# A change to a kernel

A Trainium2 kernel in raw Bass. Each change is traced through the code before it is run; then its result is given, and at the end why.

## The inputs

From the reference program:

~~~python
D_MODEL = 1024
BATCH = 1
SEQ = 2048
DEPTH = 1
DEC_BATCH = 1
DEC_SEQ = 64
PAST_LEN = 2048
CHUNK = 64
WINDOW = 128
WIN_CHUNKS = WINDOW // CHUNK
SWA_ROWS = min(WINDOW, PAST_LEN)
HEAD_DIM = 64
N_HEADS_A = D_MODEL // HEAD_DIM
N_KV_A = N_HEADS_A // 4
Q_PER_KV = N_HEADS_A // N_KV_A
D_ATTN = N_HEADS_A * HEAD_DIM
D_KV = N_KV_A * HEAD_DIM
D_SSD = D_MODEL
SSD_HEAD_DIM = 64
N_HEADS_B = D_SSD // SSD_HEAD_DIM
N_GROUPS = 2
HEADS_PER_GROUP = N_HEADS_B // N_GROUPS
D_STATE = 128
CONV_W = 4
D_CONV = D_SSD + 2 * N_GROUPS * D_STATE
SSD_CHUNK = 64
N_BUCKETS = 32
MAX_DISTANCE = 128
EPS = 1e-6
NEG_INF = -1e30
SPLITS = (D_ATTN, D_KV, D_KV, D_ATTN, D_CONV, D_SSD, N_HEADS_B, D_MODEL, D_MODEL)
D_IN = 2 * D_ATTN + 2 * D_KV + D_CONV + D_SSD + N_HEADS_B + 2 * D_MODEL
kernel_name = 'hybrid_swa_sink_ssd_streaming_step'
_drawn_inputs = setup_inputs
def setup_inputs(seed: int = 0) -> dict:
    key = jax.random.key(seed)
    ks = jax.random.split(key, 24)
    def nrm(k, shape, s=1.0):
        return s * jax.random.normal(k, shape, jnp.float32)
    dt0 = jnp.exp(jax.random.uniform(ks[14], (DEPTH, N_HEADS_B), jnp.float32, math.log(1e-3), math.log(1e-1)))
    return {
        'x_prompt': nrm(ks[0], (BATCH, SEQ, D_MODEL)),
        'x_sample': nrm(ks[1], (DEC_BATCH, DEC_SEQ, D_MODEL)),
        'cache_k': nrm(ks[2], (DEPTH, DEC_BATCH, SWA_ROWS, N_KV_A, HEAD_DIM)),
        'cache_v': nrm(ks[3], (DEPTH, DEC_BATCH, SWA_ROWS, N_KV_A, HEAD_DIM)),
        'state_conv': nrm(ks[4], (DEPTH, DEC_BATCH, CONV_W - 1, D_CONV)),
        'state_ssm': nrm(ks[5], (DEPTH, DEC_BATCH, N_HEADS_B, SSD_HEAD_DIM, D_STATE), 0.3),
        'rel_table': nrm(ks[6], (N_BUCKETS, N_HEADS_A), 0.5),
        'norm_w': 1.0 + nrm(ks[7], (DEPTH, D_MODEL), 0.1),
        'w_in': nrm(ks[8], (DEPTH, D_MODEL, D_IN), D_MODEL ** -0.5),
        'q_norm_w': 1.0 + nrm(ks[9], (DEPTH, HEAD_DIM), 0.1),
        'k_norm_w': 1.0 + nrm(ks[10], (DEPTH, HEAD_DIM), 0.1),
        'sinks': nrm(ks[11], (DEPTH, N_HEADS_A), 0.5),
        'conv_w': nrm(ks[12], (DEPTH, CONV_W, D_CONV), CONV_W ** -0.5),
        'conv_b': nrm(ks[13], (DEPTH, D_CONV), 0.02),
        'dt_bias': dt0 + jnp.log(-jnp.expm1(-dt0)),
        'a_log': jnp.log(jax.random.uniform(ks[15], (DEPTH, N_HEADS_B), jnp.float32, 1.0, 16.0)),
        'd_skip': 1.0 + nrm(ks[16], (DEPTH, N_HEADS_B), 0.1),
        'ssd_norm_w': 1.0 + nrm(ks[17], (DEPTH, D_SSD), 0.1),
        'w_o_attn': nrm(ks[18], (DEPTH, D_ATTN, D_MODEL), D_ATTN ** -0.5),
        'w_o_ssd': nrm(ks[19], (DEPTH, D_SSD, D_MODEL), D_SSD ** -0.5),
        'w_out': nrm(ks[20], (DEPTH, D_MODEL, D_MODEL), D_MODEL ** -0.5),
    }
def setup_inputs(seed=0):
    import zlib
    import numpy as np
    out = dict(_drawn_inputs(seed))
    spreads = {}
    factors = {'rel_table': 2.927, 'q_norm_w': 8.0, 'sinks': 64.0}
    for name, (base, spread) in spreads.items():
        noise = np.random.default_rng([zlib.crc32(name.encode()), seed]).standard_normal(out[name].shape)
        drawn = base * np.exp(spread * noise) if base else spread * noise
        out[name] = __import__('jax').numpy.asarray(drawn.astype(out[name].dtype))
    for name, factor in factors.items():
        out[name] = (out[name] * factor).astype(out[name].dtype)
    return out
~~~

## The kernel

This version passes the check below. Parts that the changes do not touch are left out, as marked.

~~~python
from contextlib import ExitStack
import numpy as np
import concourse.bass as bass
from concourse import mybir
FP32 = mybir.dt.float32
F32R = mybir.dt.float32r
ALU = mybir.AluOpType
ACT = mybir.ActivationFunctionType
AX = mybir.AxisListType
P = 128
D = 1024
KT = D // P
SEQ = 2048
SAMPLE = 64
TOK = SEQ + SAMPLE
CHUNK = 64
HEAD = 64
NKV = 4
NH = 16
PAIRS = NH // 2
NSTATE = 128
NCONV = 1536
TAPS = 4
UNITS = 5
BLOCK = 424
BANK = 512
TILES = SEQ // P
EPS = 1e-6
NEG = -1e30
T_Q, T_K, T_V, T_ZA, T_XBC, T_ZB, T_DT, T_GA, T_GB = 0, 8, 10, 12, 20, 32, 40, 41, 49
# ... lines 31 to 36 left out
def pieces():
    cut = [(*block_cols(b), b) for b in range(UNITS - 1)]
    last = (UNITS - 1) * BLOCK
    return cut + [(last, SEQ - last, UNITS - 1), (SEQ, SAMPLE, UNITS - 1)]
def spread(ap, n):
    return ap.unsqueeze(2).to_broadcast([ap.shape[0], ap.shape[1], n])
def split_matmul(pe, out, hi, lo, whi, wlo, first, last, more=False):
    pe.matmul(out, hi, whi, start=first, stop=False, skip_group_check=more)
    pe.matmul(out, hi, wlo, start=False, stop=False, skip_group_check=more)
    return pe.matmul(out, lo, whi, start=False, stop=last, skip_group_check=more)
ARENA = 12256
PARTS = {
# ... lines 49 to 55 stand in the diff
    "o_b11": (0, 4 * 512), "o_b12": (2048, 4 * 512), "o_b22": (4160, 4 * 512), "o_b21": (6208, 4 * 512),
    "o_rows": (8256, D), "part": (9440, 2 * 4 * 352), "s_feat0": (9440, 20 * P), "s_norm": (12000, KT), "s_d": (12008, KT),
    "o_rows1": (9440, D), "o_rows2": (10464, D), "o_rows3": (11488, 4 * P),
}
def arena(io, name, pattern=None, **sizes):
    at, n = PARTS[name]
    v = io.arena[:, at:at + n]
    return v if pattern is None else v.rearrange("p (" + pattern + ") -> p " + pattern, **sizes)
def project_inputs(nc, io):
    io.stack = ExitStack()
    io.arena = io.stack.enter_context(nc.sbuf_tensor("arena", [P, ARENA], FP32))
    io.sems = {n: nc.alloc_semaphore(name=n) for n in (
# ... lines 68 to 70 left out
    with ctx:
        def sb(name, shape, dt=FP32):
            return ctx.enter_context(nc.sbuf_tensor(name, shape, dt))
        def pb(name, shape):
            return ctx.enter_context(nc.psum_tensor(name, shape, FP32))
# ... lines 76 to 78 left out
        PASSES, NB, XR = 3, 352, 88
# ... lines 80 to 85 left out
        NREL = io.bucket_onehot.shape[1]
# ... lines 87 to 108 left out
        half = sb("half", [P, 1])
# ... lines 110 to 157 left out
        params = sem("params")
# ... lines 159 to 196 left out
        LAST = PAIR_COUNT - 1
# ... lines 198 to 288 left out
        def _(sp):
# ... lines 290 to 301 left out
            def store(n):
# ... lines 303 to 308 left out
                sp.dma_start(io.proj[T:T + 2, :, p * PW:(p + 1) * PW].rearrange("t p n -> p t n"),
                             row[:, n % 2, :, :]).then_inc(stored[n % 2] if n < ALL - 1 else io.sems["last_stored"], 16)
            def store_sums(n):
                p, i = divmod(n, PAIR_COUNT)
                sp.wait_ge(sums_kept, Q_PAIRS * p + i + 1)
                for f in range(2):
                    for side in range(2):
                        r = 32 * (2 * f + side)
                        c = p * PW + side * NB
                        sp.dma_start(io.q_sums[4 * i + 2 * f:4 * i + 2 * f + 2, c:c + NB],
# ... lines 319 to 357 stand in the diff
                    .then_inc(io.sems[f"a_w_loaded{q}"], 16)
            load_x(0)
# ... lines 360 to 376 left out
            sp.dma_start(dt_bias[:, :], io.dt_bias.partition_broadcast(P)).then_inc(dt_params, 16)
            sp.dma_start(a_exp[:, :], io.a_log.partition_broadcast(P)).then_inc(dt_params, 16)
# ... lines 379 to 553 left out
            def normalise(g):
                act.wait_ge(rstd_ready, g + 1)
                after(act, xt_ready, 2 * g - 2)
                act.activation(xs_buffer(g)[0:XR, :], x_buffer(g)[0:XR, :], ACT.Copy, scale=stat[0:XR, g % 4, 2:3])\
                    .then_inc(xs_ready, 1)
# ... lines 559 to 586 left out
                def high(j):
                    m = n - 1 if j == 4 else n
                    if 0 <= m and m + 1 < ALL:
                        split_hi(m + 1, j)
                    if 0 <= m and m % PAIR_COUNT == LAST and m + 1 < ALL:
                        h_high(m // PAIR_COUNT + 1, j)
# ... lines 593 to 635 left out
        def _(dve):
# ... lines 637 to 642 left out
            def normalise(g):
                dve.wait_ge(rstd_ready, g + 1)
                after(dve, xt_ready, 2 * g - 2 if g < XT else 2 * g)
                dve.tensor_scalar(xs_buffer(g)[0:XR, :], x_buffer(g)[0:XR, :], stat[0:XR, g % 4, 2:3], None,
                                  ALU.mult).then_inc(xs_ready, 1)
# ... lines 648 to 670 left out
            def low(n, j):
                if n < ALL:
                    dve.wait_ge(whi_ready, products_to(n, j))
                    dve.tensor_tensor(wl[:, j], left(n, j), wh[:, j].bitcast(FP32), ALU.subtract).then_inc(wlo_ready, 1)
# ... lines 675 to 810 left out
            dve.wait_ge(params, 16 * (2 * TAPS))
            for n in range(ALL):
                p, i = divmod(n, PAIR_COUNT)
                turn = p + 1 < PASSES and i == LAST
# ... lines 815 to 818 left out
                if p == PASSES - 1 and i == 16:
# ... lines 820 to 826 stand in the diff
                    add_dt(0)
# ... lines 828 to 831 left out
                if n:
                    low(n, 4)
# ... lines 834 to 994 left out
def after(eng, sem, count):
    if not (isinstance(count, int) and count <= 0):
        eng.wait_ge(sem, count)
def arrived(m, slot, dmas=1):
    return 8 * dmas * (m + 2 - slot)
# ... lines 1000 to 1004 left out
class TokenTile:
    def __init__(self, m):
        self.sample = isinstance(m, int) and m == TILES
        self.col = m * P
        self.n = SAMPLE if self.sample else P
        self.chunks = self.n // CHUNK
def load_split_weights(w_dram, raw, w_hi, w_lo, loaded, hi_ready, lo_ready):
# ... lines 1012 to 1017 left out
    def high(act, q):
        act.wait_ge(loaded[q % SLOTS], 16 * (q // SLOTS + 1))
        act.activation(w_hi[:, :, q * QUARTER:(q + 1) * QUARTER], raw[q % SLOTS], ACT.Copy).then_inc(hi_ready, 1)
    def low(eng, q):
        eng.wait_ge(hi_ready, q + 1)
        eng.wait_ge(loaded[q % SLOTS], 16 * (q // SLOTS + 1))
        eng.tensor_tensor(w_lo[:, :, q * QUARTER:(q + 1) * QUARTER], raw[q % SLOTS],
                          w_hi[:, :, q * QUARTER:(q + 1) * QUARTER].bitcast(FP32), ALU.subtract)\
            .then_inc(lo_ready, 1)
    return load, high, low
def attend(nc, io):
    ctx = ExitStack()
    with ctx:
        def sb(name, shape, dt=FP32):
            return ctx.enter_context(nc.sbuf_tensor("a_" + name, shape, dt))
        def pb(name, shape):
            return ctx.enter_context(nc.psum_tensor("a_" + name, shape, FP32))
        def sem(name):
            return io.semaphores.enter_context(nc.semaphore("a_" + name))
# ... lines 1037 to 1043 stand in the diff
        z = sb("z", [P, 2, PAIRS, P])
        gate_t = sb("gate_t", [P, 2, PAIRS, P])
# ... lines 1046 to 1050 left out
        k_win = sb("k_win", [P, 2, NKV, P + CHUNK])
        v_win = sb("v_win", [P, 2, 2, NKV * HEAD])
        bias = arena(io, "a_bias", "t n", t=PAIRS)
        score = sb("score", [P, NKV, 2, 2, P + 2])
        prob = sb("prob", [P, NKV, 2, 2, P + 2])
        prob_n = sb("prob_n", [P, 2, 2, 2, P])
        prob_t = sb("prob_t", [P, 2, 2, 2, P])
# ... lines 1058 to 1066 left out
        q_stat = sb("q_stat", [P, 2, 2, NH])
        half = sb("half", [P, NH])
# ... lines 1069 to 1071 left out
        sink = arena(io, "a_sink")
        s_ps = pb("s_ps", [P, 2, 2, 2, P])
        pt_ps = pb("pt_ps", [P, 2, 2, P])
        pv_ps = pb("pv_ps", [P, 2, 2, P])
# ... lines 1076 to 1083 left out
        S = {n: sem(n) for n in names.split()}
        S["params"], S["bias_loaded"] = io.sems["a_params"], io.sems["a_bias_loaded"]
        w_loaded = [io.sems["a_w_loaded0"], io.sems["a_w_loaded1"], sem("w_loaded2")]
        kv_in = [io.sems["a_kv_in0"], sem("kv_in1")]
        q_in = [io.sems["a_q_in0"], sem("q_in1")]
        sums_in = [io.sems["a_sums_in0"], sem("sums_in1")]
        for n in ("s_tables_in", "s_acs_in", "s_first_state", "s_feat_in0", "s_norm_in"):
            io.sems[n] = io.semaphores.enter_context(nc.semaphore(n))
        z_in = [sem("z_in0"), sem("z_in1")]
        g_in = [sem("g_in0"), sem("g_in1")]
        branch_out = [sem("branch_out0"), sem("branch_out1")]
        load_w, high_w, low_w = load_split_weights(io.w_o_attn, w_raw, w_hi, w_lo, w_loaded,
                                                   S["w_hi_ready"], S["w_lo_ready"])
        NREL = io.bucket_onehot.shape[1]
# ... lines 1098 to 1106 left out
        def is_tile(m, tile):
            return isinstance(m, int) and m == tile
        def has_next(m):
            return not is_tile(m, TILES)
        def has_prev(m, tiles=1):
            return not (isinstance(m, int) and m < tiles)
        def feature_rows(first, n, col, cols):
            return io.proj[first:first + n, :, bass.ds(col, cols)].rearrange("t p n -> p t n")
        @block.sync
        def _(sp):
            def load_kv(m, slot):
# ... lines 1118 to 1120 left out
                lead = CHUNK if not (isinstance(m, int) and (m == 0 or t.sample)) else 0
                k_at = P - t.n
                sp.dma_start(k_raw[slot][:, :, k_at:P], feature_rows(T_K, 2, t.col, t.n)).then_inc(kv_in[slot], 16)
                sp.dma_start(v_raw[slot][:, :, CHUNK - lead:CHUNK + t.n],
                             feature_rows(T_V, 2, t.col - lead, lead + t.n)).then_inc(kv_in[slot], 16)
# ... lines 1126 to 1145 stand in the diff
                sp.dma_start(z[:, slot, :, 0:t.n], feature_rows(T_ZA, PAIRS, t.col, t.n)).then_inc(z_in[slot], 16)
            def load_g(m, slot):
                t = TokenTile(m)
                after(sp, S["branch_ready"], 2 * m - 2)
                sp.dma_start(gate_t[:, slot, :, 0:t.n], feature_rows(T_GA, PAIRS, t.col, t.n))\
                    .then_inc(g_in[slot], 16)
            def store(m, slot):
                t = TokenTile(m)
                sp.wait_ge(S["branch_ready"], 2 * m + 2)
                sp.dma_start(tile_rows(io.branch, m), branch[:, slot, :, 0:t.n])\
                    .then_inc(branch_out[slot], 16)
            load_z(0, 0)
            load_kv(1, 1)
            sp.wait_ge(S["const"], 1)
            load_sums(1, 1)
            load_w(sp, 2)
# ... lines 1162 to 1168 stand in the diff
            def refill(m, slot):
                if has_prev(m):
                    load_z(m + 1, 1 - slot)
                if not is_tile(m, TILES - 1):
                    load_kv(m + 2, slot)
                    load_sums(m + 2, slot)
                if has_prev(m, 3):
# ... lines 1176 to 1228 left out
        def _(pool):
            pool.memset(half[:, :], -0.5).then_inc(S["setup_done"], 1)
            pool.wait_ge(S["setup_done"], 1)
            def key_norms(m, slot):
                pool.wait_ge(S["k_mean"], m + 1)
                pool.tensor_tensor(k_stat[:, 2, :], k_stat[:, 1, :], half[:, 0:NKV], ALU.pow).then_inc(S["k_rstd"], 1)
            def query_norms(m, slot):
                pool.wait_ge(S["q_mean"], m + 1)
                pool.tensor_tensor(q_stat[:, slot, 1, :], q_stat[:, slot, 0, :], half[:, :], ALU.pow).then_inc(S["q_rstd"], 1)
            def normalise(m, g):
                t = TokenTile(m)
                pool.wait_ge(S["rden_r"], NKV * m + g + 1)
                after(pool, S["pt_ready"], NKV * m + g - 1)
                n = t.chunks
                r = rden[:, g, :].rearrange("p (a c) -> p a c", c=2)[:, :, 0:n]
                for a in range(2):
                    last = pool.tensor_tensor(prob_n[:, g % 2, a, 0:n, :], prob[:, g, a, 0:n, 0:P],
                                              spread(r[:, a, :], P), ALU.mult)
                last.then_inc(S["probn"], 1)
            def low(m, slot, g):
                t = TokenTile(m)
                pool.wait_ge(S["athi_ready"], NKV * m + g + 1)
                pool.tensor_tensor(at_lo[:, slot, 2 * g:2 * g + 2, 0:t.n], at[:, 2 * g:2 * g + 2, 0:t.n],
                                   at_hi[:, slot, 2 * g:2 * g + 2, 0:t.n].bitcast(FP32), ALU.subtract)\
                    .then_inc(S["atlo_ready"], 1)
            key_norms(0, 0)
# ... lines 1255 to 1273 stand in the diff
            def key_rows(m, slot):
                act.wait_ge(S["kr_ready"], m + 1)
# ... lines 1276 to 1298 left out
            def exps(m, g):
# ... lines 1300 to 1303 left out
                for a in range(2):
                    for c in range(t.chunks):
                        i = 2 * a + c
                        last = act.activation(prob[:, g, a, c, 0:P + 1], score[:, g, a, c, 0:P + 1], ACT.Exp,
                                              bias=neg_max[:, g, i:i + 1], accum_out=den[:, g, i:i + 1])
                last.then_inc(S["exped"], 1)
            def turned(m, g):
# ... lines 1311 to 1313 left out
                act.activation(prob_t[:, g % 2, :, 0:t.chunks, :], pt_ps[:, :, 0:t.chunks, :], ACT.Copy)\
                    .then_inc(S["ptcopied"], 1)
            def high(m, slot, g):
                t = TokenTile(m)
                act.wait_ge(S["at_ready"], NKV * m + g + 1)
                after(act, S["proj_done"], m - 1)
                act.activation(at_hi[:, slot, 2 * g:2 * g + 2, 0:t.n], at[:, 2 * g:2 * g + 2, 0:t.n], ACT.Copy)\
                    .then_inc(S["athi_ready"], 1)
            def out_rows(m, h):
                t = TokenTile(m)
                act.wait_ge(S["proj_done"], m + 1)
# ... lines 1325 to 1331 stand in the diff
            key_window(0, 0)
            exps(0, 0)
            def step(m, slot):
                if has_prev(m, 2):
# ... lines 1336 to 1370 stand in the diff
        @block.vector
# ... lines 1372 to 1381 stand in the diff
                dve.tensor_reduce(k_stat[:, 0, :], k_sq[:, :, :], AX.X, ALU.add).then_inc(S["k_summed"], 1)
                dve.wait_ge(S["k_summed"], m + 1)
                after(dve, S["k_rstd"], m)
                dve.tensor_scalar(k_stat[:, 1, :], k_stat[:, 0, :], 1.0 / HEAD, EPS, ALU.mult, ALU.add)\
                    .then_inc(S["k_mean"], 1)
            def key_scale(m, slot):
                t = TokenTile(m)
                lo = CHUNK if t.sample else 0
# ... lines 1390 to 1406 left out
            def query_means(m, slot):
                t = TokenTile(m)
                dve.wait_ge(S["ssq_ready"], m + 1)
                after(dve, S["scored"], NKV * (m - 1))
                n = PAIRS * t.chunks
                src, dst = x2[:, 2 * P:2 * P + n], q_stat[:, slot, 0, 0:n]
# ... lines 1413 to 1428 stand in the diff
                    dve.memset(score[:, g, :, 0, 0:CHUNK], NEG).then_inc(S["first_masked"], 1)
                    dve.wait_ge(S["first_masked"], g + 1)
                dve.tensor_reduce(neg_max[:, g, :].rearrange("p (a c) -> p a c", c=2)[:, :, 0:t.chunks],
                                  score[:, g, :, 0:t.chunks, 0:P + 1], AX.X, ALU.max, negate=True)\
                    .then_inc(S["nmax"], 1)
            def carry(m, slot):
                dve.wait_ge(S["k_win_ready"], m)
                after(dve, S["scores"], NKV * (m - 1))
                dve.tensor_copy(k_win[:, slot, :, 0:CHUNK], k_win[:, 1 - slot, :, P:P + CHUNK])\
                    .then_inc(S["k_carried"], 1)
            def recip(m, g):
# ... lines 1440 to 1442 left out
                v = [x[:, g, :].rearrange("p (a c) -> p a c", c=2)[:, :, 0:t.chunks] for x in (rden, den)]
# ... lines 1444 to 1450 stand in the diff
                dve.tensor_tensor(at[:, 2 * g:2 * g + 2, 0:t.n], pv_ps[:, g % 2, :, 0:t.n],
                                  z[:, slot, 2 * g:2 * g + 2, 0:t.n], ALU.mult).then_inc(S["at_ready"], 1)
            def branches(m, slot, h):
                t = TokenTile(m)
                if h == 0:
                    after(dve, branch_out[slot], arrived(m, slot) - 16)
                    dve.wait_ge(g_in[slot], arrived(m, slot))
                dve.wait_ge(S["rt_ready"], 2 * m + h + 1)
                dve.tensor_tensor(branch[:, slot, 4 * h:4 * h + 4, 0:t.n],
                                  x2[:, :].rearrange("p (k n) -> p k n", k=4)[:, :, 0:t.n],
                                  gate_t[:, slot, 4 * h:4 * h + 4, 0:t.n], ALU.mult).then_inc(S["branch_ready"], 1)
            key_sums(0, 0)
# ... lines 1463 to 1470 stand in the diff
            def step(m, slot):
                recip(m, 1)
# ... lines 1473 to 1479 stand in the diff
                soft(m, slot, 3)
                if has_next(m):
# ... lines 1482 to 1487 stand in the diff
                if has_next(m):
                    query_means(m + 1, 1 - slot)
# ... lines 1490 to 1497 stand in the diff
                if has_next(m):
                    soft(m + 1, 1 - slot, 0)
                if has_prev(m, 2):
                    branches(m - 2, slot, 1)
# ... lines 1502 to 1507 stand in the diff
                branches(TILES - 1, 1, h)
# ... lines 1509 to 1511 left out
        def _(pe):
            def keys_values(m, slot):
                t = TokenTile(m)
                pe.wait_ge(kv_in[slot], arrived(m, slot, 2))
# ... lines 1516 to 1520 left out
                for w in range(t.chunks):
                    for i in range(2):
                        mm = pe.transpose(x1[:, (2 * w + i) * P:(2 * w + i + 1) * P],
                                          v_raw[slot][:, i, w * CHUNK:w * CHUNK + P], ident)
                mm.then_inc(S["vt_ready"], 1)
            def keys_turned(m, slot):
                pe.wait_ge(S["k_twice_r"], m + 1)
                pe.wait_ge(S["v_ready"], m + 1)
                for g in range(NKV):
                    mm = pe.transpose(x1[:, g * P:(g + 1) * P],
# ... lines 1531 to 1553 stand in the diff
                after(pe, S["ptcopied"], NKV * m + g)
                for a in range(2):
# ... lines 1556 to 1575 stand in the diff
                    if not (isinstance(m, int) and m > TILES - 3):
# ... lines 1577 to 1601 left out
            query_sums(0, 0)
# ... lines 1603 to 1631 stand in the diff
                if has_next(m):
                    scores(m + 1, 1 - slot, 0)
# ... lines 1634 to 1643 stand in the diff
            steps(pe, step)
# ... lines 1645 to 1649 left out
def scan_states(nc, io):
    ctx = ExitStack()
    with ctx:
        def sb(name, shape, dt=FP32):
            return ctx.enter_context(nc.sbuf_tensor("s_" + name, shape, dt))
        def pb(name, shape):
            return ctx.enter_context(nc.psum_tensor("s_" + name, shape, FP32))
        def sem(name):
            return io.semaphores.enter_context(nc.semaphore("s_" + name))
        G = 2
# ... lines 1660 to 1685 left out
        rows = sb("rows", [P, 3, D])
# ... lines 1687 to 1695 left out
        half = sb("half", [P, G])
# ... lines 1697 to 1712 left out
        S = {n: sem(n) for n in names.split()}
        for n in ("tables_in", "acs_in", "first_state", "norm_in"):
            S[n] = io.sems["s_" + n]
        for n in ("o_w_loaded0", "o_w_loaded1", "o_w_loaded2", "o_rows_in0"):
            io.sems[n] = io.semaphores.enter_context(nc.semaphore(n))
# ... lines 1718 to 1733 left out
        def has_next(m):
            return not (isinstance(m, int) and m == TILES)
        def has_prev(m, tiles=1):
            return not (isinstance(m, int) and m < tiles)
# ... lines 1738 to 1829 left out
        def _(pool):
# ... lines 1831 to 1852 left out
            def gated(m, slot, g):
                t = TokenTile(m)
                pool.wait_ge(S["yx_ready"], 2 * m + g + 1)
                after(pool, S["ylo_ready"], 2 * m - 2 + g + 1)
                after(pool, S["ysq_ready"], 2 * m - 2 + g + 1)
                v = [x[:, g * GF:(g + 1) * GF].rearrange("p (k n) -> p k n", k=GT)[:, :, 0:t.n] for x in (yg, yx)]
                pool.tensor_tensor(v[0], v[1], feat[slot][:, Z0 + g * GT:Z0 + (g + 1) * GT, 0:t.n], ALU.mult)\
                    .then_inc(S["yg_ready"], 1)
            def low(m, slot, g):
                t = TokenTile(m)
                pool.wait_ge(S["yhi_ready"], 2 * m + g + 1)
                k = slice(g * GT, (g + 1) * GT)
                pool.tensor_tensor(y_lo[:, slot, k, 0:t.n],
                                   yg[:, g * GF:(g + 1) * GF].rearrange("p (k n) -> p k n", k=GT)[:, :, 0:t.n],
                                   y_hi[:, slot, k, 0:t.n].bitcast(FP32), ALU.subtract).then_inc(S["ylo_ready"], 1)
            def add_branch(m, slot, h):
# ... lines 1869 to 1871 left out
                pool.wait_ge(branch_in[slot], arrived(m, slot))
                pool.tensor_tensor(v, v, branches[slot][:, 4 * h:4 * h + 4, 0:t.n], ALU.add)\
                    .then_inc(S["merged_ready"], 1)
            def rstd(m):
# ... lines 1876 to 1878 left out
                pool.tensor_tensor(stat[0:t.n, 1, 0, :], stat[0:t.n, 0, 0, :], half[0:t.n, :], ALU.pow)\
                    .then_inc(S["rstd_ready"], 1)
            pool.wait_ge(S["tables_in"], 16)
            pool.wait_ge(S["state_turned"], 2)
            to_ends(0, 0, 0)
            to_ends(0, 0, 1)
            def step(m, slot):
                decay(m, 0)
                gated(m, slot, 0)
                if has_prev(m):
                    rstd(m - 1)
                decay(m, 1)
                if has_prev(m, 3):
                    add_branch(m - 3, 1 - slot, 1)
                gated(m, slot, 1)
# ... lines 1894 to 1908 left out
        def _(act):
            def decays(m, slot):
# ... lines 1911 to 1914 left out
                for h in range(NH):
                    if isinstance(m, int):
                        bias = acs[r, m, h:h + 1]
                    else:
                        bias = acs[r, bass.ds(m, 1), h]
                    last = act.activation(mix[r, slot, h, 0:t.n], acs_b[r, h, 0:t.n], ACT.Relu, bias=bias, scale=-1.0)
# ... lines 1921 to 1925 left out
            def first_decays(m, slot, g):
                if g == 0:
                    act.wait_ge(S["acs_in"], 16 * m + 16)
                for h in range(g * GH, (g + 1) * GH):
                    last = act.activation(mix[:, slot, h, :], acs_b[:, h, :], ACT.Relu, bias=acs[:, m, h:h + 1], scale=-1.0)
# ... lines 1931 to 1935 left out
            def decays_into(m, slot):
# ... lines 1937 to 1939 left out
                for h in range(2):
                    r = slice(h * HEAD, (h + 1) * HEAD)
                    last = act.activation(into[r, slot, :, 0:t.n],
# ... lines 1943 to 1961 left out
            def high(m, slot, g):
                t = TokenTile(m)
                v = yg[:, g * GF:(g + 1) * GF].rearrange("p (k n) -> p k n", k=GT)[:, :, 0:t.n]
                act.wait_ge(S["yg_ready"], 2 * m + g + 1)
                after(act, S["run_done"], 4 * m - 4)
                act.activation(y_hi[:, slot, g * GT:(g + 1) * GT, 0:t.n], v, ACT.Copy).then_inc(S["yhi_ready"], 1)
                after(act, S["ysum_ready"], m)
                act.activation(y_sq[:, g * GF:(g + 1) * GF].rearrange("p (k n) -> p k n", k=GT)[:, :, 0:t.n], v,
                               ACT.Square).then_inc(S["ysq_ready"], 1)
# ... lines 1971 to 2300 left out
def project_out(nc, io):
    ctx = ExitStack()
    with ctx:
        def sb(name, shape, dt=FP32):
            return ctx.enter_context(nc.sbuf_tensor("o_" + name, shape, dt))
# ... lines 2306 to 2325 left out
        sums = arena(io, "o_b22", "a k n", a=4, k=H)
# ... lines 2327 to 2330 left out
        S = {n: sem(n) for n in names.split()}
# ... lines 2332 to 2433 left out
            def high(t):
                k = TokenTile(t)
                if t == TILES:
                    act.wait_ge(S["product_ready"], product_at(PAIRS_TO - 1, 1))
                elif t > 1:
                    act.wait_ge(S["product_ready"], 2 * (t - 2) + 2)
                act.wait_ge(rows_in[t % 4], rows_at(t))
                for h in range(2):
                    act.activation(m_hi[:, left_slots(t)[h], :, 0:k.n], halves[t % 4][h][:, :, 0:k.n], ACT.Copy)\
                        .then_inc(S["hi_ready"], 1)
# ... lines 2444 to 2484 left out
            def low(t):
                k = TokenTile(t)
                for h in range(2):
                    dve.wait_ge(S["hi_ready"], (2 * t if t < TILES else 2 * PLAIN) + h + 1)
                    s = left_slots(t)[h]
                    dve.tensor_tensor(m_lo[:, s, :, 0:k.n], halves[t % 4][h][:, :, 0:k.n],
                                      m_hi[:, s, :, 0:k.n].bitcast(FP32), ALU.subtract).then_inc(S["lo_ready"], 1)
# ... lines 2492 to 2649 left out
    io = Arrays()
    io.norm_w, io.w_in = ins["norm_w"][0], ins["w_in"][0]
    io.q_norm_w, io.k_norm_w = ins["q_norm_w"][0], ins["k_norm_w"][0]
    io.sinks, io.conv_w = ins["sinks"][0], ins["conv_w"][0]
    io.conv_b, io.dt_bias = ins["conv_b"][0], ins["dt_bias"][0]
    io.a_log, io.d_skip = ins["a_log"][0], ins["d_skip"][0]
    io.ssd_norm_w, io.w_o_attn = ins["ssd_norm_w"][0], ins["w_o_attn"][0]
    io.w_o_ssd, io.w_out = ins["w_o_ssd"][0], ins["w_out"][0]
    io.x_prompt = ins["x_prompt"][0]
    io.x_sample = ins["x_sample"][0]
    io.cache_k, io.cache_v = ins["cache_k"][0, 0], ins["cache_v"][0, 0]
    io.state_conv = ins["state_conv"][0, 0]
    io.state_ssm = ins["state_ssm"][0, 0].rearrange("h d n -> (h d) n")
    io.rel_table = ins["rel_table"]
    io.bucket_onehot = ins["bucket_onehot"]
    io.y_prompt, io.y_sample = outs[0][0], outs[1][0]
    io.new_k_prompt, io.new_v_prompt = outs[2][0, 0], outs[3][0, 0]
    io.new_k_sample, io.new_v_sample = outs[6][0, 0], outs[7][0, 0]
    io.new_conv = [outs[4][0, 0], outs[8][0, 0]]
    io.new_state = [outs[5][0, 0].rearrange("h d n -> (h d) n"), outs[9][0, 0].rearrange("h d n -> (h d) n")]
    def scratch(name, shape):
        return nc.dram_tensor(name, shape, FP32, kind="Internal").ap()
    io.proj = scratch("proj", [NT, P, TOK])
    io.q_sums = scratch("q_sums", [NH, TOK])
    io.rel_dram = scratch("rel_dram", [NH, CHUNK, 3 * CHUNK])
    io.branch = scratch("branch_rows", [TOK, D])
    io.acs_dram = scratch("acs_dram", [NH, TOK])
    io.dt_tables = scratch("dt_tables", [P, 5 * (TILES + 1) * NH])
    io.merged = scratch("merged_rows", [TOK, D])
    io.first_semaphores = []
# ... lines 2680 to 2700 left out
~~~

## The check

Each version is built for the chip and then run in the instruction-level simulator with its race detector on. The run must end, and the outputs must be finite and agree with the reference within bounds. A version can fail by a data race, a semaphore race, a deadlock, NaN or inf, wrong values, a read of memory that it has not written, or a refusal by the build. The simulator fills memory that was never written with NaN and refuses most reads of bytes that still belong to an earlier tile.

## Change 1, to the kernel above

~~~diff
--- before.py
+++ after.py
@@ -49,7 +49,7 @@
     "hraw": (0, 4 * 4 * 352), "xbuf": (5632, 3 * D), "q_keep": (8704, 352), "w_dt": (9056, KT * 32), "ident": (9312, P),
     "a_w0": (0, KT * 256), "a_w1": (2048, KT * 256), "a_w2": (9440, KT * 256), "a_k_raw": (4728, 2 * P), "a_v_raw": (4984, 2 * (P + CHUNK)),
     "a_q_sums": (5368, P), "a_kw": (5496, HEAD), "a_qw": (5560, HEAD), "a_sink": (5624, PAIRS),
-    "a_bias": (5632, PAIRS * P), "a_q_diag": (6656, PAIRS * 2 * P),
+    "a_bias": (5632, PAIRS * P), "a_q": (6656, PAIRS * P),
     "a_qw8": (12016, HEAD), "a_k_rows": (4160, NKV * HEAD), "a_k_sq": (4416, NKV * HEAD), "a_k_scaled": (8704, NKV * HEAD), "a_k_raw1": (8960, 2 * P),
     "s_acs_b": (0, NH * P), "s_tables": (2048, 4 * 17 * NH), "s_xde": (3136, D), "s_mix": (4160, 2 * NH * P),
     "s_w_raw": (8256, D),
@@ -319,39 +319,40 @@
                                      q_keep[r:r + 2, :]).then_inc(sums_out, 16)
             def load_attention():
                 E = io.sems
-                sp.wait_ge(E["a_cleared"], 3)
+                sp.wait_ge(E["a_cleared"], 2)
                 sp.wait_ge(sums_out, 64 * Q_PAIRS * PASSES)
                 sp.wait_ge(rel_out, 32)
                 for s in range(2):
                     sp.wait_ge(stored[s], 16 * PAIR_COUNT)
-                heads_of = io.q_sums.rearrange("(t h) n -> t h n", h=2)
+                heads_of = io.q_sums.rearrange("(g a h) n -> h g a n", a=2, h=2)
                 sp.dma_start(arena(io, "a_k_raw", "t n", t=2), io.proj[T_K:T_K + 2, :, 0:P].rearrange("t p n -> p t n"))\
                     .then_inc(E["a_kv_in0"], 16)
                 sp.dma_start(arena(io, "a_v_raw", "t n", t=2)[:, :, CHUNK:],
                              io.proj[T_V:T_V + 2, :, 0:P].rearrange("t p n -> p t n")).then_inc(E["a_kv_in0"], 16)
                 for c in range(2):
-                    sp.dma_start(arena(io, "a_q_sums")[c * PAIRS:(c + 1) * PAIRS, :].rearrange("t (h n) -> t h n", h=2),
-                                 heads_of[:, :, c * CHUNK:(c + 1) * CHUNK]).then_inc(E["a_sums_in0"], 16)
+                    for h in range(2):
+                        r = c * PAIRS + h * NKV
+                        sp.dma_start(arena(io, "a_q_sums")[r:r + NKV, :].rearrange("g (a n) -> g a n", a=2),
+                                     heads_of[h][:, :, c * CHUNK:(c + 1) * CHUNK]).then_inc(E["a_sums_in0"], 16)
                 sp.dma_start(arena(io, "a_kw"), io.k_norm_w.partition_broadcast(P)).then_inc(E["a_params"], 16)
                 sp.dma_start(arena(io, "a_qw"), io.q_norm_w.partition_broadcast(P)).then_inc(E["a_params"], 16)
                 with nc.allow_non_contiguous_dma(reason="sixteen sinks"):
+                    for a in range(2):
+                        for h in range(2):
+                            sp.dma_start(arena(io, "a_sink")[a * CHUNK:(a + 1) * CHUNK, h * NKV:(h + 1) * NKV],
+                                         io.sinks.rearrange("(g a h) -> a h g", a=2, h=2)[a, h, :]
+                                         .partition_broadcast(CHUNK)).then_inc(E["a_params"], 16)
+                for a in range(2):
                     for h in range(2):
-                        sp.dma_start(arena(io, "a_sink")[h * HEAD:(h + 1) * HEAD, :],
-                                     io.sinks.rearrange("(t h) -> h t", h=2)[h, :].partition_broadcast(HEAD))\
-                            .then_inc(E["a_params"], 16)
-                for h in range(2):
-                    sp.dma_start(arena(io, "a_bias", "t n", t=PAIRS)[h * CHUNK:(h + 1) * CHUNK],
-                                 bass.AP(io.rel_dram.tensor, h * CHUNK * NREL + CHUNK - 1,
-                                         [[NREL - 1, CHUNK], [2 * CHUNK * NREL, PAIRS], [1, P]]))\
-                        .then_inc(E["a_bias_loaded"], 16)
+                        sp.dma_start(arena(io, "a_bias", "t n", t=PAIRS)[a * CHUNK:(a + 1) * CHUNK,
+                                                                         h * NKV:(h + 1) * NKV],
+                                     bass.AP(io.rel_dram.tensor, (2 * a + h) * CHUNK * NREL + CHUNK - 1,
+                                             [[NREL - 1, CHUNK], [4 * CHUNK * NREL, NKV], [1, P]]))\
+                            .then_inc(E["a_bias_loaded"], 16)
             def load_attention_queries():
-                diag = arena(io, "a_q_diag", "t c n", t=PAIRS, c=2)
-                for h in (1, 0):
-                    lo = h * HEAD
-                    for c in range(2):
-                        sp.dma_start(diag[lo:lo + HEAD, :, c, lo:lo + CHUNK],
-                                     io.proj[T_Q:T_Q + PAIRS, lo:lo + HEAD, c * CHUNK:(c + 1) * CHUNK]
-                                     .rearrange("t p n -> p t n")).then_inc(io.sems["a_q_in0"], 16)
+                sp.dma_start(arena(io, "a_q", "t n", t=PAIRS),
+                             io.proj[T_Q:T_Q + PAIRS, :, 0:P].rearrange("t p n -> p t n"))\
+                    .then_inc(io.sems["a_q_in0"], 16)
             def load_attention_weights(q):
                 sp.dma_start(arena(io, f"a_w{q}", "k n", k=KT),
                              io.w_o_attn.rearrange("(k p) n -> p k n", p=P)[:, :, q * 2 * P:(q + 1) * 2 * P])\
@@ -820,7 +821,6 @@
                     dve.wait_ge(tables_out, 32)
                     dve.memset(arena(io, "a_q_sums"), 0.0).then_inc(io.sems["a_cleared"], 1)
                     dve.memset(arena(io, "a_v_raw", "t n", t=2)[:, :, 0:CHUNK], 0.0).then_inc(io.sems["a_cleared"], 1)
-                    dve.memset(arena(io, "a_q_diag"), 0.0).then_inc(io.sems["a_cleared"], 1)
                 if n == 0:
                     keep_dt(0)
                 if n == 1:
@@ -1037,7 +1037,7 @@
         w_hi = sb("w_hi", [P, KT, D], F32R)
         w_lo = sb("w_lo", [P, KT, D], F32R)
         w_raw = [arena(io, f"a_w{q}", "k n", k=KT) for q in range(3)]
-        q_diag = [arena(io, "a_q_diag", "t c n", t=PAIRS, c=2), sb("q_diag", [P, PAIRS, 2, P])[:, :, :, :]]
+        q = [arena(io, "a_q", "t n", t=PAIRS), sb("q", [P, PAIRS, P])[:, :, :]]
         q_sums = [arena(io, "a_q_sums"), sb("q_sums", [P, P])[:, :]]
         k_raw = [arena(io, "a_k_raw", "t n", t=2), arena(io, "a_k_raw1", "t n", t=2)]
         v_raw = [arena(io, "a_v_raw", "t n", t=2), sb("v_raw", [P, 2, P + CHUNK])[:, :, :]]
@@ -1126,20 +1126,16 @@
             def load_q(m, slot):
                 t = TokenTile(m)
                 after(sp, S["scores"], NKV * m - NKV)
-                for h in (1, 0):
-                    lo = h * HEAD
-                    for c in range(t.chunks):
-                        q_rows = io.proj[T_Q:T_Q + PAIRS, lo:lo + HEAD, c * CHUNK:TOK]
-                        sp.dma_start(q_diag[slot][lo:lo + HEAD, :, c, lo:lo + CHUNK],
-                                     q_rows[:, :, bass.ds(t.col, CHUNK)].rearrange("t p n -> p t n"))\
-                            .then_inc(q_in[slot], 16)
+                sp.dma_start(q[slot][:, :, 0:t.n], feature_rows(T_Q, PAIRS, t.col, t.n)).then_inc(q_in[slot], 16)
             def load_sums(m, slot):
                 t = TokenTile(m)
                 after(sp, S["ssq_ready"], m - 1)
                 for c in reversed(range(t.chunks)):
-                    sums = io.q_sums.rearrange("(t h) n -> t h n", h=2)[:, :, c * CHUNK:TOK]
-                    sp.dma_start(q_sums[slot][c * PAIRS:(c + 1) * PAIRS, :].rearrange("t (h n) -> t h n", h=2),
-                                 sums[:, :, bass.ds(t.col, CHUNK)]).then_inc(sums_in[slot], 16)
+                    for h in range(2):
+                        r = c * PAIRS + h * NKV
+                        sums = io.q_sums.rearrange("(g a h) n -> h g a n", a=2, h=2)[h][:, :, c * CHUNK:TOK]
+                        sp.dma_start(q_sums[slot][r:r + NKV, :].rearrange("g (a n) -> g a n", a=2),
+                                     sums[:, :, bass.ds(t.col, CHUNK)]).then_inc(sums_in[slot], 16)
             def load_z(m, slot):
                 t = TokenTile(m)
                 after(sp, S["at_ready"], NKV * m - NKV)
@@ -1162,7 +1158,6 @@
             load_z(1, 1)
             sp.wait_ge(io.sems["last_stored"], 16)
             load_g(0, 0)
-            sp.wait_ge(S["const"], 3)
             load_q(1, 1)
             load_w(sp, 3)
             load_g(1, 1)
@@ -1255,19 +1250,20 @@
             query_norms(0, 0)
             def step(m, slot):
                 normalise(m, 0)
-                if has_prev(m):
-                    low(m - 1, 1 - slot, 3)
                 normalise(m, 1)
                 if has_next(m):
                     key_norms(m + 1, 1 - slot)
-                low(m, slot, 0)
+                if has_prev(m):
+                    low(m - 1, 1 - slot, 2)
+                    low(m - 1, 1 - slot, 3)
                 normalise(m, 2)
-                low(m, slot, 1)
-                normalise(m, 3)
                 if has_next(m):
                     query_norms(m + 1, 1 - slot)
-                low(m, slot, 2)
+                normalise(m, 3)
+                low(m, slot, 0)
+                low(m, slot, 1)
             steps(pool, step)
+            low(TILES, 0, 2)
             low(TILES, 0, 3)
         @block.scalar
         def _(act):
@@ -1325,7 +1321,7 @@
                 after(act, S["rt_ready"], 2 * m - 2 + h + 1)
                 act.activation(out_row[0:t.n, h * BANK:(h + 1) * BANK], o_ps[0:t.n, h, :], ACT.Copy)\
                     .then_inc(S["row_ready"], 1)
-            act.wait_ge(S["params"], 16 * 4)
+            act.wait_ge(S["params"], 16 * 6)
             act.mul(qw8, qw, HEAD ** -0.5).then_inc(S["sink_set"], 1)
             key_rows(0, 0)
             value_rows(0, 0)
@@ -1336,35 +1332,36 @@
                     out_rows(m - 2, 0)
                     out_rows(m - 2, 1)
                 exps(m, 1)
-                if has_prev(m):
-                    high(m - 1, 1 - slot, 3)
                 turned(m, 0)
                 if has_next(m):
                     key_rows(m + 1, 1 - slot)
                     value_rows(m + 1, 1 - slot)
+                if has_prev(m):
+                    high(m - 1, 1 - slot, 2)
+                    high(m - 1, 1 - slot, 3)
                 if is_tile(m, 0):
                     high_w(act, 0)
                 exps(m, 2)
                 turned(m, 1)
                 if is_tile(m, 0):
                     high_w(act, 1)
-                high(m, slot, 0)
                 exps(m, 3)
                 if is_tile(m, 0):
                     high_w(act, 2)
+                high(m, slot, 0)
                 high(m, slot, 1)
                 if has_next(m):
                     key_window(m + 1, 1 - slot)
                 turned(m, 2)
                 if is_tile(m, 0):
                     high_w(act, 3)
-                high(m, slot, 2)
                 turned(m, 3)
                 if has_next(m):
                     exps(m + 1, 0)
             steps(act, step)
             out_rows(TILES - 1, 0)
             out_rows(TILES - 1, 1)
+            high(TILES, 0, 2)
             high(TILES, 0, 3)
             out_rows(TILES, 0)
             out_rows(TILES, 1)
@@ -1372,10 +1369,11 @@
         def _(dve):
             dve.memset(q_sums[1], 0.0).then_inc(S["const"], 1)
             dve.memset(k_win[:, 0, :, 0:CHUNK], 0.0).then_inc(S["const"], 1)
-            dve.wait_ge(S["params"], 16 * 4)
+            dve.wait_ge(S["params"], 16 * 6)
             for g in range(NKV):
                 for c in range(2):
-                    dve.tensor_copy(score[:, g, :, c, P:P + 1], sink[:, 2 * g:2 * g + 2].unsqueeze(2))\
+                    dve.tensor_copy(score[:, g, :, c, P:P + 1],
+                                    sink.rearrange("p (h g) -> p h g", h=2)[:, :, g:g + 1])\
                         .then_inc(S["sink_set"], 1)
             def key_sums(m, slot):
                 dve.wait_ge(S["k_squared"], m + 1)
@@ -1413,16 +1411,16 @@
                 dve.tensor_scalar(dst, src, 1.0 / HEAD, EPS, ALU.mult, ALU.add).then_inc(S["q_mean"], 1)
             def soft(m, slot, g):
                 t = TokenTile(m)
-                dve.wait_ge(S["scores"], NKV * m + g + 1)
+                dve.wait_ge(S["scores"], NKV * m + g - g % 2 + 2)
                 if g == 0:
                     dve.wait_ge(S["q_rstd"], m + 1)
                 after(dve, S["exped"], NKV * (m - 1) + g + 1)
-                for a in range(2):
+                for h in range(2):
                     for c in range(t.chunks):
-                        i = c * PAIRS + 2 * g + a
-                        last = dve.scalar_tensor_tensor(score[:, g, a, c, 0:P], s_ps[:, g % 2, a, c, :],
-                                                        q_stat[:, slot, 1, i:i + 1], bias[:, 2 * g + a, :],
-                                                        ALU.mult, ALU.add)
+                        i = h * NKV + g
+                        last = dve.scalar_tensor_tensor(score[:, g, h, c, 0:P], s_ps[:, h, g % 2, c, :],
+                                                        q_stat[:, slot, 1, c * PAIRS + i:c * PAIRS + i + 1],
+                                                        bias[:, i, :], ALU.mult, ALU.add)
                 last.then_inc(S["scored"], 1)
                 dve.wait_ge(S["scored"], NKV * m + g + 1)
                 if isinstance(m, int) and m == 0:
@@ -1444,7 +1442,7 @@
                 dve.reciprocal(*v).then_inc(S["rden_r"], 1)
             def gated(m, slot, g):
                 t = TokenTile(m)
-                dve.wait_ge(S["pv_ready"], NKV * m + g + 1)
+                dve.wait_ge(S["pv_ready"], NKV * m + g - g % 2 + 2)
                 if g == 0:
                     dve.wait_ge(z_in[slot], arrived(m, slot))
                 after(dve, S["atlo_ready"], NKV * (m - 1) + g + 1)
@@ -1463,8 +1461,7 @@
             dve.wait_ge(S["sink_set"], 1 + 2 * NKV)
             key_scale(0, 0)
             query_means(0, 0)
-            dve.memset(q_diag[1], 0.0).then_inc(S["const"], 1)
-            dve.wait_ge(S["bias_loaded"], 32)
+            dve.wait_ge(S["bias_loaded"], 64)
             soft(0, 0, 0)
             soft(0, 0, 1)
             recip(0, 0)
@@ -1473,7 +1470,6 @@
                 soft(m, slot, 2)
                 if has_next(m):
                     key_sums(m + 1, 1 - slot)
-                gated(m, slot, 0)
                 if is_tile(m, 0):
                     low_w(dve, 0)
                 recip(m, 2)
@@ -1482,6 +1478,7 @@
                     key_scale(m + 1, 1 - slot)
                     if not is_tile(m, TILES - 1):
                         carry(m + 1, 1 - slot)
+                gated(m, slot, 0)
                 gated(m, slot, 1)
                 if is_tile(m, 0):
                     low_w(dve, 1)
@@ -1490,8 +1487,6 @@
                 recip(m, 3)
                 if is_tile(m, 0):
                     low_w(dve, 2)
-                gated(m, slot, 2)
-                if is_tile(m, 0):
                     low_w(dve, 3)
                 if has_prev(m, 2):
                     branches(m - 2, slot, 0)
@@ -1502,6 +1497,7 @@
                 if has_next(m):
                     soft(m + 1, 1 - slot, 1)
                     recip(m + 1, 0)
+                gated(m, slot, 2)
                 gated(m, slot, 3)
             steps(dve, step)
             for h in range(2):
@@ -1531,23 +1527,25 @@
                                       k_twice[:, g, :, :].rearrange("p a d -> p (a d)"), ident)
                 mm.then_inc(S["kd_ready"], 1)
             def query_sums(m, slot):
-                pe.wait_ge(sums_in[slot], arrived(m, slot, 2) - (16 if is_tile(m, TILES) else 0))
+                pe.wait_ge(sums_in[slot], arrived(m, slot, 4) - (32 if is_tile(m, TILES) else 0))
                 pe.wait_ge(S["k_squared"], m + 1)
                 pe.wait_ge(S["k_copied"], m + 1)
                 pe.transpose(x2[:, 2 * P:3 * P], q_sums[slot], ident).then_inc(S["ssq_ready"], 1)
-            def scores(m, slot, g):
-                t = TokenTile(m)
-                if g == 0:
-                    pe.wait_ge(q_in[slot], arrived(m, slot, 4) - (32 if t.sample else 0))
+            def scores(m, slot, half):
+                t = TokenTile(m)
+                if half == 0:
+                    pe.wait_ge(q_in[slot], arrived(m, slot))
                     pe.wait_ge(S["k_win_ready"], m + 1)
                     if not t.sample:
                         after(pe, S["k_carried"], m)
-                after(pe, S["scored"], NKV * m + g - 1)
-                for a in range(2):
+                after(pe, S["scored"], NKV * m + 2 * half)
+                for g in (2 * half, 2 * half + 1):
                     for c in range(t.chunks):
-                        mm = pe.matmul(s_ps[:, g % 2, a, c, :], q_diag[slot][:, 2 * g + a, c, :],
-                                       k_win[:, slot, g, c * CHUNK:c * CHUNK + P], start=True, stop=True)
-                mm.then_inc(S["scores"], 1)
+                        for h in range(2):
+                            r = slice(h * HEAD, (h + 1) * HEAD)
+                            mm = pe.matmul(s_ps[:, h, g % 2, c, :], q[slot][r, 2 * g:2 * g + 2, c * CHUNK:(c + 1) * CHUNK],
+                                           k_win[r, slot, g, c * CHUNK:c * CHUNK + P], start=True, stop=True)
+                    mm.then_inc(S["scores"], 1)
             def turn(m, g):
                 t = TokenTile(m)
                 pe.wait_ge(S["probn"], NKV * m + g + 1)
@@ -1556,20 +1554,22 @@
                     for c in range(t.chunks):
                         mm = pe.transpose(pt_ps[:, a, c, :], prob_n[:, g % 2, a, c, :], ident)
                 mm.then_inc(S["pt_ready"], 1)
-            def values(m, slot, g):
-                t = TokenTile(m)
-                pe.wait_ge(S["ptcopied"], NKV * m + g + 1)
-                if g == 0:
+            def values(m, slot, half):
+                t = TokenTile(m)
+                pe.wait_ge(S["ptcopied"], NKV * m + 2 * half + 2)
+                if half == 0:
                     pe.wait_ge(S["v_ready"], m + 1)
                     if t.sample:
                         pe.wait_ge(S["cache_k_in"], 32)
-                after(pe, S["at_ready"], NKV * m + g)
-                for c in range(t.chunks):
-                    for h in range(2):
-                        mm = pe.matmul(pv_ps[h * HEAD:(h + 1) * HEAD, g % 2, :, c * CHUNK:(c + 1) * CHUNK],
-                                       v_win[:, slot, c, g * HEAD:(g + 1) * HEAD],
-                                       prob_t[:, g % 2, :, c, h * CHUNK:(h + 1) * CHUNK], start=True, stop=True)
-                mm.then_inc(S["pv_ready"], 1)
+                after(pe, S["at_ready"], NKV * m + 2 * half)
+                for g in (2 * half, 2 * half + 1):
+                    for c in range(t.chunks):
+                        for h in range(2):
+                            mm = pe.matmul(pv_ps[h * HEAD:(h + 1) * HEAD, g % 2, :, c * CHUNK:(c + 1) * CHUNK],
+                                           v_win[:, slot, c, g * HEAD:(g + 1) * HEAD],
+                                           prob_t[:, g % 2, h, c, :].rearrange("p (a n) -> p a n", a=2),
+                                           start=True, stop=True)
+                    mm.then_inc(S["pv_ready"], 1)
             def turn_rows(m, slot, h):
                 t = TokenTile(m)
                 if h == 0:
@@ -1603,29 +1603,25 @@
             keys_turned(0, 0)
             pe.wait_ge(S["const"], 2)
             scores(0, 0, 0)
-            scores(0, 0, 1)
             def step(m, slot):
                 def part(*ks):
                     if has_prev(m):
                         project(m - 1, 1 - slot, ks)
-                scores(m, slot, 2)
+                scores(m, slot, 1)
                 if has_next(m):
                     keys_values(m + 1, 1 - slot)
                 turn(m, 0)
                 part(0, 1)
-                values(m, slot, 0)
                 turn(m, 1)
-                scores(m, slot, 3)
                 part(2)
-                values(m, slot, 1)
                 if has_next(m):
                     query_sums(m + 1, 1 - slot)
+                values(m, slot, 0)
                 part(3)
+                turn(m, 2)
                 if has_next(m):
                     keys_turned(m + 1, 1 - slot)
-                turn(m, 2)
                 part(4)
-                values(m, slot, 2)
                 if has_prev(m, 2):
                     turn_rows(m - 2, slot, 0)
                 part(5)
@@ -1634,10 +1630,8 @@
                 if has_prev(m, 2):
                     turn_rows(m - 2, slot, 1)
                 turn(m, 3)
-                if has_next(m):
-                    scores(m + 1, 1 - slot, 1)
                 part(6)
-                values(m, slot, 3)
+                values(m, slot, 1)
                 part(7)
                 if not has_prev(m):
                     pe.wait_ge(S["w_lo_ready"], 4)
~~~

### Trace

1. The diff, in order.
 - PARTS: `a_q_diag` (6656, 2048 columns) becomes `a_q` (6656, 1024 columns).
 - `load_attention`: cleared count 3→2; `a_q_sums`, `a_sink` and `a_bias` reordered, 4 DMAs each.
 - `load_attention_queries`: one DMA. The DVE clear of the diagonal goes.
 - `attend`: `q` replaces `q_diag`; `load_q` is one DMA, `load_sums` four; `const` 3 wait removed.
 - Pool and ACT: `low`/`high` for g=2,3 move later; params wait becomes 96.
 - DVE: sink copies, `soft`, `gated` indices and waits; bias wait 64; order of `gated` and `low_w(3)`.
 - PE: `query_sums`, `scores` and `values` by halves, new order.

2. Arena. `a_q` spans 6656..7680, inside the old 6656..8704, over `xbuf` (5632..8704). What now orders the SP write after the readers of `xbuf`? The removed memset did not carry that alone. `sp.wait_ge(E["a_cleared"], 2)` still needs the two DVE memsets at p=2, i=16, and VectorE is strict FIFO. Its own `normalise` reads precede them. ACT's reads feed `xs_ready` or come, in ACT's order, before rows whose stores SP awaits with `stored[s]`. `a_bias` is written over `xbuf` by the same chain. No other printed part lies in that range.

3. Head mapping. Projection tile t=2g+a, rows h*64, holds head 4g+2a+h. The stationary `q[slot][r, 2g:2g+2, c*64:...]` is 64 rows by 2×64 columns, so output partition is a*64+n and h picks `s_ps[:, h]`. Bias at rows a, column h*4+g starts at (2a+h)*CHUNK*NREL with step 4*CHUNK*NREL per g: head 4g+2a+h. The sinks use `(g a h) -> a h g`, destination column h*4+g, read by `sink.rearrange("p (h g)...")[:, :, g:g+1]` as [P,2,1], matching score's [P,2,1]. `q_sums` row c*8+h*4+g, columns (a n), turns into partition a*64+n, column c*8+i with i=h*4+g, exactly what `soft` reads. All agree.

4. Are the half-height operands legal and complete? `k_win` comes from transposing `k_twice[:, g, :, :]` as (a d), so both 64-row halves hold the key. q and k start at the same partition, 0 or 64, as row tiles need. N is 128.

5. Row tiles and banks. The Trainium skill's PSUM page says two TensorE writes from different row tiles of one tiling mode into one bank × quadrant collide. `s_ps` is [P,2,2,2,128] fp32: the first index spans 512 words, 2 KiB, one bank. Row tile 0 always writes index 0, row tile 64 always index 1. Each is a single `start=True, stop=True` product, so the clearing of written-bits harms no open sum.

6. PE against DVE on those banks. Both g now share both banks. `scores(m, half)` waits `scored` ≥ 4m+2*half: m=0 half 1 needs 2; m=7 half 0 needs 28, all of tile 6; m=16 half 1 needs 66. `soft` waits `scores` ≥ 4m+g-g%2+2: m=0 g=0 needs 2, g=1 needs 2, g=2 needs 4; m=16 g=3 needs 68. So reads start after both groups are written and writes start after both are read. MATMULs complete in order, so the increment on the last product covers h=0 as well.

7. `pv_ps` is one bank. `values` waits `at_ready` ≥ 4m+2*half; `gated` waits `pv_ready` ≥ 4m+2 or 4m+4. The same exclusion holds. Output rows h*64, tiles a, columns c*64+n come from `prob_t[:, g%2, h, c, (a n)]`: head 4g+2a+h in tile 2g+a, which fits `z` and `w_o`. `prob_t[g%2]` is read for g=0 and 1 after `ptcopied` ≥ 4m+2, and holds both. Lines 1311-1313, the wait before its overwrite, are left out; the count `pv_ready` is still raised once per g in order.

8. Counts. `q_in`: 8*(m+2-slot) gives 16 at m=0 and m=1, 144 at m=16: nine DMAs. `sums_in`: 64 at m=0; at m=16, 576-32=544 = 8*64+32, and the sample loads two DMAs. The next load into a slot waits `ssq_ready`, so generations do not mix. Params: 2+4 DMAs, 96. Bias: 4 DMAs, 64. `const` now has two increments; SP needs 1, PE needs 2. `load_q(1,1)` fills a fresh `q[1]` wholly, so the lost wait guarded only the clear; `last_stored` remains. `load_q(m)` waits `scores` ≥ 4m-4, the end of tile m-2. The sample reads columns 0:64 only, which it loads.

9. `x2`: does `query_sums(m+1)` overwrite rows that `branches(m-3, 1)` still reads? PE's `scores(m,1)` comes first and needs `soft(m,1)`, which DVE issues after `branches(m-3,1)`. Ordered.

10. Cycle search, step m. PE needs soft(m,1), then turn(m,0), turn(m,1); `values(m,0)` needs turned(m,1), which ACT reaches after high(m-1,2..3). Those need gated(m-1,2..3), waiting on values(m-1,1), the end of PE's previous step. DVE reaches gated(m-1,2) after soft(m,0), soft(m,1), recip(m,0): these need scores(m,0), issued before values(m-1,1), and exps(m,0), issued after turned(m-1,3). turned(m-1,3) needs turn(m-1,3), before values(m-1,1). No loop.

11. Second half. gated(m,0) and gated(m,1) need values(m,0) and old `atlo_ready` counts 4(m-1)+1, +2, raised in Pool's step m-1. high(m,1) then key_window(m+1) release scores(m+1,0); its soft(m,3) precedes gated(m,0) on DVE. key_window needs keys_turned(m+1), after turn(m,2), fed by normalise(m,2), after low(m-1,3). Pool's query_norms(m+1) needs query_means(m+1), after gated(m,1): reached. part(4) needs low(m-1,2), also reached. values(m,1) needs turned(m,3) and `at_ready` 4m+2. Closed.

12. First tile: low_w(3) precedes soft(1,0) and needs high_w(3), behind turned(0,2), which needs only turn(0,2), key_window(1) and earlier work. `load_w(sp, 3)` follows loads with no late wait; its own slot wait (1012-1017) is left out, but low_w(0) runs early. Last tile: `low(TILES,0,2)`, `(0,3)` and `high(TILES,0,2)`, `(0,3)` complete counts 67 and 68. out_rows(15) comes before them and needs only part(7) of step 16 and the turned rows of tile 14.

13. `at` is single: gated(m,g) waits `atlo_ready` 4(m-1)+g+1, after Pool's read, itself after ACT's. The orders g=0,1,2,3 stay monotonic on DVE, ACT and Pool. The parameter `half` in PE's helpers hides the tensor only there; Pool still uses the tensor.

14. Weighing: the riskiest new access is the pair of concurrent row tiles into `s_ps`, closed by `s_ps[:, h, g % 2, c, :]` placing each in its own bank, with `scored` ≥ 4m+2*half against DVE. Counts, mapping and the order traced above close; the residue includes left-out waits and builder handling of the two-dimensional stationary operand. A pass is forecast.

Verdict before the run: it passes the check (chance of passing: 88 in 100).

### Result

The version was refused by the build.

~~~text
AssertionError: matmul: the stationary operand (lhsT) lowers to [[12256, 64], [128, 2], [1, 64]], which must be a [K, M] pattern with exactly one free dimension (got 3 dims including the partition dim); slice or rearrange lhsT so its free dims merge (the compiler back end: "RHS AP can only have one free dimension")
  line 2678, in build: attend(nc, io)
  line 1507, in attend: @block.tensor
  line 1605, in _: scores(0, 0, 0)
  line 1546, in scores: mm = pe.matmul(s_ps[:, h, g % 2, c, :], q[slot][r, 2 * g:2 * g + 2, c * CHUNK:(c + 1) * CHUNK],
~~~

## Why change 1 failed

Another version passed the same check. Against the failing version (the hunks that bear on the fault; one other is left out):

~~~diff
--- before.py
+++ after.py
@@ -350,9 +350,10 @@
                                              [[NREL - 1, CHUNK], [4 * CHUNK * NREL, NKV], [1, P]]))\
                             .then_inc(E["a_bias_loaded"], 16)
             def load_attention_queries():
-                sp.dma_start(arena(io, "a_q", "t n", t=PAIRS),
-                             io.proj[T_Q:T_Q + PAIRS, :, 0:P].rearrange("t p n -> p t n"))\
-                    .then_inc(io.sems["a_q_in0"], 16)
+                for c in range(2):
+                    sp.dma_start(arena(io, "a_q", "c t n", c=2, t=PAIRS)[:, c],
+                                 io.proj[T_Q:T_Q + PAIRS, :, c * CHUNK:(c + 1) * CHUNK].rearrange("t p n -> p t n"))\
+                        .then_inc(io.sems["a_q_in0"], 16)
             def load_attention_weights(q):
                 sp.dma_start(arena(io, f"a_w{q}", "k n", k=KT),
                              io.w_o_attn.rearrange("(k p) n -> p k n", p=P)[:, :, q * 2 * P:(q + 1) * 2 * P])\
@@ -1037,7 +1038,7 @@
         w_hi = sb("w_hi", [P, KT, D], F32R)
         w_lo = sb("w_lo", [P, KT, D], F32R)
         w_raw = [arena(io, f"a_w{q}", "k n", k=KT) for q in range(3)]
-        q = [arena(io, "a_q", "t n", t=PAIRS), sb("q", [P, PAIRS, P])[:, :, :]]
+        q = [arena(io, "a_q", "c t n", c=2, t=PAIRS), sb("q", [P, 2, PAIRS, CHUNK])[:, :, :, :]]
         q_sums = [arena(io, "a_q_sums"), sb("q_sums", [P, P])[:, :]]
         k_raw = [arena(io, "a_k_raw", "t n", t=2), arena(io, "a_k_raw1", "t n", t=2)]
         v_raw = [arena(io, "a_v_raw", "t n", t=2), sb("v_raw", [P, 2, P + CHUNK])[:, :, :]]
@@ -1126,7 +1127,10 @@
             def load_q(m, slot):
                 t = TokenTile(m)
                 after(sp, S["scores"], NKV * m - NKV)
-                sp.dma_start(q[slot][:, :, 0:t.n], feature_rows(T_Q, PAIRS, t.col, t.n)).then_inc(q_in[slot], 16)
+                for c in range(t.chunks):
+                    rows = io.proj[T_Q:T_Q + PAIRS, :, c * CHUNK:TOK]
+                    sp.dma_start(q[slot][:, c], rows[:, :, bass.ds(t.col, CHUNK)].rearrange("t p n -> p t n"))\
+                        .then_inc(q_in[slot], 16)
             def load_sums(m, slot):
                 t = TokenTile(m)
                 after(sp, S["ssq_ready"], m - 1)
@@ -1534,7 +1538,7 @@
             def scores(m, slot, half):
                 t = TokenTile(m)
                 if half == 0:
-                    pe.wait_ge(q_in[slot], arrived(m, slot))
+                    pe.wait_ge(q_in[slot], arrived(m, slot, 2) - (16 if t.sample else 0))
                     pe.wait_ge(S["k_win_ready"], m + 1)
                     if not t.sample:
                         after(pe, S["k_carried"], m)
@@ -1543,7 +1547,8 @@
                     for c in range(t.chunks):
                         for h in range(2):
                             r = slice(h * HEAD, (h + 1) * HEAD)
-                            mm = pe.matmul(s_ps[:, h, g % 2, c, :], q[slot][r, 2 * g:2 * g + 2, c * CHUNK:(c + 1) * CHUNK],
+                            mm = pe.matmul(s_ps[:, h, g % 2, c, :],
+                                           q[slot][r, c, 2 * g:2 * g + 2, :].rearrange("p a n -> p (a n)"),
                                            k_win[r, slot, g, c * CHUNK:c * CHUNK + P], start=True, stop=True)
                     mm.then_inc(S["scores"], 1)
             def turn(m, g):
~~~

The new `scores` passes `q[slot][r, 2 * g:2 * g + 2, c * CHUNK:(c + 1) * CHUNK]` as the stationary operand. `q` is laid out `"t n"` with n = 128, so consecutive tiles lie 128 words apart, while the slice takes only 64 columns of each. The free dimensions are [128, 2] and [1, 64]. They merge only if the outer step equals the inner count, and 128 is not 64. With the partition entry [12256, 64], the row pitch of the arena, that makes the three dimensions in the message. The deciding rule comes from the message: lhsT must be a [K, M] pattern with exactly one free dimension. The build stops at the first call, `scores(0, 0, 0)`.

The repair stores each 64-token chunk apart: `"c t n"` in the arena and `[P, 2, PAIRS, CHUNK]` for the other slot. The tile step is then 64, so `q[slot][r, c, 2 * g:2 * g + 2, :].rearrange("p a n -> p (a n)")` is [1, 128]. Both loads become one DMA per chunk, and the wait becomes `arrived(m, slot, 2) - (16 if t.sample else 0)`: 32 at tile 0, and 272 at tile 16, which is eight full tiles of 32 plus one DMA of 16. The layout change cures the refusal; the operand becomes truly mergeable.

On a chip. The build refuses this version, so no program exists and nothing reaches a chip.

The trace in hindsight. Step 4 went wrong. It asked whether the half-height operands are "legal and complete" and, beyond noting that both halves of `k_win` hold the key, tested only the start partition and N = 128. Step 3 had already written the operand as "64 rows by 2×64 columns", but neither step computed its strides. Step 14 then named the "two-dimensional stationary operand" as residue and still forecast a pass.

The printed code gave the numbers: `arena(io, "a_q", "t n", t=PAIRS)` over PAIRS * P words has a tile step of 128, and `c * CHUNK:(c + 1) * CHUNK` takes 64. The replaced code, `q_diag[slot][:, 2 * g + a, c, :]`, had one contiguous free dimension of 128, so this was a new kind of operand. In `values` the two-tile pattern is the moving operand and the output, while the stationary `v_win[:, slot, c, g * HEAD:(g + 1) * HEAD]` keeps a single free dimension.

The counts of step 8 recount correctly for the failing version.

Step 2 is also wrong that no other printed part lies over `a_q` (6656..7680): `s_mix` spans 4160..8256 and `o_b21` spans 6208..8256. Both already overlapped the old `a_q_diag`, and this slip has no part in the refusal.

To carry over. When a change widens a matmul's stationary operand from one tile to a slice across two, write out its [step, count] pairs and check that the free dimensions merge into one (outer step = inner step × inner count).
